# A change to a kernel

A Trainium2 kernel in raw Bass. Each change is traced through the code before it is run; then its result is given, and at the end why.

## The inputs

From the reference program:

~~~python
D_MODEL = 1024
BATCH = 1
SEQ = 256
DEPTH = 1
ATTN_HEADS = 8
ATTN_KV_HEADS = 2
ATTN_GROUP = ATTN_HEADS // ATTN_KV_HEADS
ATTN_HEAD_DIM = 64
ATTN_WIDTH = ATTN_HEADS * ATTN_HEAD_DIM
KV_WIDTH = ATTN_KV_HEADS * ATTN_HEAD_DIM
WINDOW = 128
ATTN_BLOCK = 128
HGRN_HEADS = 4
HGRN_DK = 128
HGRN_DV = 128
HGRN_WIDTH = HGRN_HEADS * HGRN_DK
HGRN_V_WIDTH = HGRN_HEADS * HGRN_DV
HGRN_CHUNK = 32
N_BRANCHES = 2
IN_WIDTH = ATTN_WIDTH + 2 * KV_WIDTH + 2 * HGRN_WIDTH + 2 * HGRN_V_WIDTH + N_BRANCHES * D_MODEL
PEER_HEADS = 8
PEER_N_KEYS = 128
PEER_N_EXPERTS = PEER_N_KEYS * PEER_N_KEYS
PEER_KEY_DIM = 128
PEER_TOPK = 16
PEER_TOKEN_BLOCK = 128
EPS = 1e-6
MASK_VALUE = -1e30
N_MEM = 256
D_MIX = D_MODEL
D_A = D_MIX // 4
D_B = D_MIX // 4
D_C = D_MIX // 2
H_A = 4
H_B = 4
H_C = 4
DH_A = D_A // H_A
DH_B = D_B // H_B
DH_C = D_C // H_C
CHUNK = 128
CONV_B = 31
CONV_C = 4
CONV_F = 3
N_XHEADS = 4
DH_X = D_MODEL // N_XHEADS
D_FF = ((8 * D_MODEL // 3 + 255) // 256) * 256
def setup_inputs(seed=0):
    out = dict(first_inputs(seed))
    for name, value in second_inputs(seed + 1).items():
        if name != "x":
            out[name + "_2"] = value
    return out
def setup_inputs(seed=0):
    import zlib
    import numpy as np
    out = dict(_drawn_inputs(seed))
    spreads = {}
    factors = {'hgrn_lb_logits': 3.351,
     'norm_mix_g_2': 2.989,
     'b_igate_2': 64.0,
     'ln_a_g_2': 8.0,
     'ln_a_b_2': 8.0,
     'conv_b_b_2': 4.061,
     'gn_b_g_2': 8.0,
     'gn_b_b_2': 8.0,
     'conv_c_b_2': 3.574,
     'hn_c_g_2': 7.824,
     'skip_c_2': 8.0,
     'norm_x_g_2': 8.0,
     'norm_mem_g_2': 8.0,
     'norm_ffn_g_2': 11.962,
     'conv_f_b_2': 17.227,
     'final_g_2': 7.844}
    for name, (base, spread) in spreads.items():
        noise = np.random.default_rng([zlib.crc32(name.encode()), seed]).standard_normal(out[name].shape)
        drawn = base * np.exp(spread * noise) if base else spread * noise
        out[name] = __import__('jax').numpy.asarray(drawn.astype(out[name].dtype))
    for name, factor in factors.items():
        out[name] = (out[name] * factor).astype(out[name].dtype)
    return out
~~~

## The kernel

This version passes the check below. Parts that the changes do not touch are left out, as marked.

~~~python
from contextlib import ExitStack
import numpy as np
import concourse.bass as bass
from concourse import mybir
ALU = mybir.AluOpType
ACT = mybir.ActivationFunctionType
F32 = mybir.dt.float32
F32R = mybir.dt.float32r
BF16 = mybir.dt.bfloat16
F16 = mybir.dt.float16
U32 = mybir.dt.uint32
I32 = mybir.dt.int32
AX = mybir.AxisListType.X
P = 128
D = 1024
# ... lines 16 to 23 left out
NRAW = 4
NSPL = 3
OB = 8
OP = OB // 2
GATE_UP = 2.0 ** 15
NG = 32
NJ = P // NG
# ... lines 31 to 40 stand in the diff
    ("w_in_hi", 4),
    ("w_in_g", 16),
    ("w_ap", 4),
    ("w_hp", 4),
    ("w_out", 8),
    ("w_pq", 16),
    ("u", 128),
# ... lines 48 to 61 left out
KEEP = [
    ("ident", 128), ("g_mix", 8), ("g_ffn", 8), ("g_mix2", 8), ("g_x2", 8), ("g_mem2", 8), ("g_ffn2", 8),
    ("iota", 128), ("iota16", 16),
    ("cfw", 66), ("cfb", 22), ("pick", NG),
# ... lines 66 to 84 left out
BASE, NU = {}, 0
for _name, _k in STREAMS:
    BASE[_name] = NU
# ... lines 88 to 98 left out
        first[name] = len(last)
        for u in range(a, b, size):
            n[by] += 1
            last.append(BASE[name] + u + size - 1)
            freed.append((by, n[by]))
    return last, freed, first
PAIR_LAST, PAIR_FREED, PAIR = pair_table()
# ... lines 106 to 112 stand in the diff
    return BASE["w2_t"] + 6 <= slot < BASE["w2_t"] + 14
def low_table():
    out, n = [], {"lo_dve": 0, "lo_pool": 0}
    for i in range(NU):
        by = "lo_pool" if on_pool(i) else "lo_dve"
        n[by] += 1
        out.append((by, n[by]))
# ... lines 120 to 129 left out
U1_STEPS = (1,) * 13 + (2,)
SEMS = """
hi lo_dve lo_pool w acc0 acc1 acc2 ev_act ev_dve
n_sq n_sum n_rstd n_scaled n_scaled0 n_tr n_hi n_lo r_add r_part final half
sig lb_dve lb_act at_bias at_pe at_act at_dve hi_ev hg_pe hg_act hg_dve mg_sum mg_hi mg_lo
sc_pe sc_act rt_pe rt_act rt_dve g_og g_pe g_mul ca_hi ca_lo
wsT wg_hi wg_lo gr_pe gr_act gr_dve ma_pe ma_act ma_dve ma_pool mb_pe mb_act mb_dve mc_pe mc_act mc_dve
# ... lines 137 to 143 stand in the diff
        self.sem, self.n = sem, 0
    def __call__(self, ins):
        self.n += 1
        return ins.then_inc(self.sem, 1)
class Side:
    def __init__(self):
        self.lists, self.marks = [[], [], [], []], set()
# ... lines 151 to 166 left out
def build(nc, x, mem, wdram, keep_d, con0_d, con1_d, con2_d, keys_d, w2c_d, gf_d, gf2_d,
          gffn_d, utab, out):
    ctx = ExitStack()
    with ctx:
        def sb(name, n, dt=F32, c=ctx):
            return c.enter_context(nc.sbuf_tensor(name, [P, n], dt))
        def sem(name):
            return ctx.enter_context(nc.semaphore(name))
# ... lines 175 to 179 left out
        xres = sb("xres", 2048)
        hTh = sb("hTh", 2048, F32R)
        hTl = sb("hTl", 2048, F32R)
        small = sb("small", 256)
# ... lines 184 to 198 left out
            R1 = (sb("R1h", 4096, F32R, c), sb("R1l", 4096, F32R, c))
        with ExitStack() as c:
            A2 = sb("A2", 32768, c=c)
        with ExitStack() as c:
            R3 = (sb("R3h", 4096, F32R, c), sb("R3l", 4096, F32R, c))
            A3 = sb("A3", 24576, c=c)
        A4 = sb("A4", 8192)
# ... lines 206 to 212 stand in the diff
                             "s_mem", "s_out", "s_w0", "s_rest"))
        def pick(tile, at, table):
            def f(name, a=0, b=None):
                o, n = table[name]
                return tile[:, at + o + a:at + o + (n if b is None else b)]
            return f
        def t3(ap, a):
# ... lines 220 to 228 left out
        def a2(at, n):
            return A2[:, at:at + n]
# ... lines 231 to 234 left out
        K_ = pick(keep, 0, KOFF)
# ... lines 236 to 265 left out
        lbv = small[:, 16:20]
        omlb = small[:, 20:24]
        lbs = small[:, 24:48]
        ats = small[:, 64:96]
        decay = small[:, 128:160]
        mhalf = small[:, 250:251]
# ... lines 272 to 285 left out
        qT = t3(a2(11776, 4096), 16)
        sc_store = [a2(15872, 2048), a2(17920, 2048)]
        scw = a2(19968, 2048)
        cand = a2(22016, 2048)
        candw = a2(24064, 2048)
        oh2 = a2(28160, 2048)
        keys = a2(26112, 2048)
        val = a2(30208, 256)
        idx = a2(30464, 256)
        idxf = a2(30720, 256)
        best = a2(30976, 128)
        posu = a2(31104, 384)
        posf = a2(31488, 256)
        bex = scw[:, 256:384]
        sel_i = [scw[:, 0:128], scw[:, 128:256]]
        acts = t3(A2[:, 0:P * TD], P)
        hrep = a2(31744, 1024)
# ... lines 303 to 314 stand in the diff
            return t3((hTh, hTl)[part][:, :], 8)[:, n % 8, :]
        memx = a3(0, 2048)
        mscr = a3(2048, 2048)
        yT = two(sub(R3, 0, 2048), 8)
        mT = two(sub(R3, 2048, 4096), 8)
        assert 8192 + at0 + 2048 <= TD * 70 and 8192 + at0 + 4096 <= TD * 79
        C2 = pick(A3, 0, OFF2)
# ... lines 322 to 350 left out
        cols20 = small[:, 64:84]
        Rc, emc, wic = cols20[:, 0:8], cols20[:, 8:16], cols20[:, 16:20]
        hst = small[:, 84:132]
        hmv = t3(small[:, 132:148], 8)
        dn, hq, hs, hb = (small[:, o:o + 8] for o in (148, 156, 164, 208))
        stg = small[:, 176:208]
# ... lines 357 to 364 left out
        sx = small[:, 200:248]
# ... lines 366 to 375 left out
        def pe_program(e):
# ... lines 377 to 956 left out
            lin_T(BASE["u"], 62, hTv, KD, steps=U1_STEPS, c0=NG)
            side.drain()
            lin_T(BASE["u"] + 62, G_DENSE - 62, hTv, KD, c0=NG)
            side.lists[0] += [gates(0), gates(1)]
            lin_T(BASE["u"] + G_DENSE, P - G_DENSE, hTv, KD, c0=NG)
            for i in range(4):
                use(i)
            for n in range(128):
# ... lines 965 to 972 left out
                if m == 127:
                    e.wait_ge(s["pk_used"], 2 * NPK)
                    for h in range(2):
                        mm(banks[h][0:NG, :], K_("pick"), pk_acc[:, h * 512:(h + 1) * 512], False, False)
# ... lines 977 to 1055 left out
        def act_program(e):
# ... lines 1057 to 1059 left out
            def act(o, i, func, **kw):
                return e.activation(o, i, func, **kw)
            def hi(i):
# ... lines 1063 to 1067 left out
                act(W(i)[0], raw[i % NRAW][:, :], ACT.Copy).then_inc(s["hi"], 1)
            def squares(src, scratch, b, h):
                o = b * D + h * 512
                act(scratch[:, o:o + 512], src[:, o:o + 512], ACT.Square, scale=float(D ** -0.5),
                    accum_out=small[:, 4 * b + h:4 * b + h + 1]).then_inc(s["n_sq"], 1)
            def residual_squares(r, scratch, blocks=range(TB)):
                for b in blocks:
                    for h in range(2):
                        e.wait_ge(s["r_add"], 4 * r + 2 * b + h + 1)
                        squares(xres, scratch, b, h)
            def part_squares(r, scratch):
                for b, h, n in ((0, 0, 512), (0, 1, 512), (1, 0, 512), (1, 1, 256)):
# ... lines 1080 to 1084 left out
                    act(scratch[:, o:o + n], xres[:, o:o + n], ACT.Square, scale=float(D ** -0.5),
                        accum_out=small[:, 4 * b + h:4 * b + h + 1]).then_inc(s["n_sq"], 1)
            def scaled0(r, dst, n=4):
                e.wait_ge(s["n_rstd"], 2 * r + 1)
                for c in range(n):
                    act(dst[:, c * 256:c * 256 + 256], xres[:, c * 256:c * 256 + 256], ACT.Copy, scale=small[:, 2:3]
                        ).then_inc(s["n_scaled0"], 1)
            def norm_hi_tiles(j, gname, tiles=range(KD)):
                for k in tiles:
                    e.wait_ge(s["n_tr"], 8 * j + k + 1)
                    o = k // 4 * 256
                    act(hTv[0][:, k, :], banks[k % 4][:, o:o + 256], ACT.Copy, scale=K_(gname, k, k + 1)
                        ).then_inc(s["n_hi"], 1)
            def norm_hi(j, gname, dst, k2, bks=(0, 1, 2, 3)):
                e.wait_ge(s["n_tr"], 8 * j + 4 + k2 + 1)
                for kk in range(2):
                    k = 2 * k2 + kk
                    act(dst[0][:, k, :], banks[bks[k2]][:, kk * 256:(kk + 1) * 256], ACT.Copy,
                        scale=K_(gname, k, k + 1)).then_inc(s["n_hi"], 1)
# ... lines 1104 to 1123 left out
            def attention(blk):
# ... lines 1125 to 1130 left out
                for h in range((4, 3)[blk]):
                    act(Ev[:, h, :], Sv[:, h, :], ACT.Exp, bias=mx[:, h:h + 1], accum_out=sm_[:, h:h + 1])
                yield
                if blk:
                    for h in range(3, 6):
                        act(Ev[:, h, :], Sv[:, h, :], ACT.Exp, bias=mx[:, h:h + 1], accum_out=sm_[:, h:h + 1])
                    yield
                for h in range((4, 6)[blk], 8):
                    ins = act(Ev[:, h, :], Sv[:, h, :], ACT.Exp, bias=mx[:, h:h + 1], accum_out=sm_[:, h:h + 1])
# ... lines 1140 to 1144 left out
                for kv in range(2):
                    for a in range(blk + 1):
                        g = kv * (blk + 1) + a
                        e.wait_ge(s["at_pe"], p0 + 4 + g + 1)
                        act(pTv[kv][:, a, :, :], t3(banks[g][:, :], 4), ACT.Copy).then_inc(s["at_act"], 1)
                    yield
                e.wait_ge(s["at_pe"], p0 + 4 + 2 * (blk + 1) + 1)
                act(yaT[0][:, :, blk * P:(blk + 1) * P], t3(banks[(2, 0)[blk]][:, :], 4), ACT.Copy
                    ).then_inc(s["at_act"], 1)
                yield
            def hgrn():
# ... lines 1156 to 1164 left out
                act(h_kinv, h_b, ACT.Exp, scale=-1.0).then_inc(s["hg_act"], 1)
# ... lines 1166 to 1171 left out
                for b in range(TB):
                    e.wait_ge(s["hg_pe"], b + 3)
                    act(kdT[:, b], t3(banks[b][:, :], 4), ACT.Copy).then_inc(s["hg_act"], 1)
# ... lines 1175 to 1186 left out
                e.wait_ge(own.sem, own.n)
                act(h_b, h_b, ACT.Exp, scale=-0.5).then_inc(s["hg_act"], 1)
# ... lines 1189 to 1191 left out
                act(yhT[0].rearrange("p a b -> p (a b)"), yo, ACT.Copy).then_inc(s["hg_act"], 1)
# ... lines 1193 to 1216 left out
            def cut_acts(n):
# ... lines 1218 to 1222 left out
                act(cut(0, n)[:, NG:T], acts[:, n, :], ACT.Copy).then_inc(s["ca_hi"], 1)
# ... lines 1224 to 1236 left out
            def bridge():
# ... lines 1238 to 1240 left out
                for b in range(TB):
                    for h in range(2):
                        e.wait_ge(s["final"], 2 * b + h + 1)
                        squares(xres, scr3, b, h)
# ... lines 1245 to 1248 left out
            def gate_rows():
# ... lines 1250 to 1253 left out
                e.wait_ge(own.sem, own.n)
# ... lines 1255 to 1259 left out
                act(emm, mm_, ACT.Exp, scale=-1.0).then_inc(s["gr_act"], 1)
# ... lines 1261 to 1263 left out
            def mixer_a():
# ... lines 1265 to 1267 left out
                act(yT[0][:, 0:2, :], t3(vg, 2), ACT.Copy).then_inc(s["ma_act"], 1)
                side.marks.add("y_a")
                yield
            def mixer_b():
# ... lines 1272 to 1282 left out
                e.wait_ge(own.sem, own.n)
                act(conv_p, conv_p, ACT.Exp, scale=-0.5).then_inc(s["mb_act"], 1)
# ... lines 1285 to 1288 left out
                for j in range(2):
                    own(act(conv_o[:, j * T:(j + 1) * T], conv_o[:, j * T:(j + 1) * T], ACT.Silu,
                            bias=C2("gnb", j, j + 1), scale=C2("gng", j, j + 1)))
                e.wait_ge(own.sem, own.n)
                act(yT[0][:, 2:4, :], t3(conv_o, 2), ACT.Copy).then_inc(s["mb_act"], 1)
                side.marks.add("y_b")
                yield
            def mixer_c():
# ... lines 1297 to 1306 left out
                for q, dst in enumerate([qTm, kTm]):
                    for j in range(2):
                        e.wait_ge(s["mc_pe"], 2 * q + j + 1)
                        act(dst[:, 2 * j:2 * j + 2, :], t3(banks[2 * q + j][:, :], 2), ACT.Copy,
                            scale=float(np.float32(P ** -0.5)) if q == 0 else 1.0).then_inc(s["mc_act"], 1)
                    yield
                for b in range(TB):
                    e.wait_ge(s["mc_pe"], 5 + b)
                    act(vn1[:, b, :, 0:P], t3(banks[b][:, :], 4), ACT.Copy).then_inc(s["mc_act"], 1)
                e.wait_ge(s["mc_pe"], 7)
                act(knm, t3(banks[2][:, :], 4), ACT.Copy).then_inc(s["mc_act"], 1)
                for h in range(4):
                    act(xcv[:, h, :], xcv[:, h, :], ACT.Copy, scale=C2("skip", h, h + 1)).then_inc(s["mc_act"], 1)
                yield
                e.wait_ge(s["gr_dve"], 5)
                for h in range(4):
                    e.wait_ge(*((s["hd_pe"], 3), (s["hd_mask"], 1))[h // 2])
                    for c in range(2):
                        o = (h % 2) * 256 + c * P
                        ins = act(Em[:, h, c, :], banks[2 + h // 2][:, o:o + P], ACT.Exp, scale=-1.0,
# ... lines 1327 to 1329 left out
                for h in range(4):
                    e.wait_ge(s["hd_act"], h + 1)
                    act(ksc[:, h, :], knm[:, h, :], ACT.Copy, scale=Em[:, h, 0, P - 1:P]).then_inc(s["hd_act"], 1)
                yield
                for j in range(2):
                    e.wait_ge(s["hd_pe"], 4 + j)
                    act(cn[:, 2 * j:2 * j + 2, :], t3(banks[2 + j][:, 0:258], 2), ACT.Copy).then_inc(s["hd_act"], 1)
                yield
                for h in range(4):
                    e.wait_ge(s["hd_pe"], 6 + h)
                    act(comb[:, h, :], banks[h][:, 258:387], ACT.Copy, scale=wic[:, h:h + 1]).then_inc(s["hd_act"], 1)
# ... lines 1341 to 1344 left out
                for h in range(4):
                    act(hn[:, h, 0, :], banks[h][:, 0:P], ACT.Identity, scale=hs[:, h:h + 1], bias=hb[:, h:h + 1]
# ... lines 1347 to 1349 left out
                for j in range(2):
                    e.wait_ge(s["hd_dve"], 13 + j)
                    act(yT[0][:, 4 + 2 * j:6 + 2 * j, :], xcT[:, 2 * j:2 * j + 2, :], ACT.Copy).then_inc(s["hd_act"], 1)
# ... lines 1353 to 1355 left out
            def cross():
                for h2 in range(2):
                    while pair[0] - PAIR["w_xq"] < 2 * (h2 + 1):
                        yield
                    for b in range(TB):
# ... lines 1361 to 1363 left out
                        for q in range(2):
                            ins = act(p2[:, g, q, :], t3(banks[b][:, :], 2)[:, q, :], ACT.Exp, bias=nm[:, q:q + 1],
                                      scale=1.0 / 16.0, accum_out=sm_[:, q:q + 1])
                        ins.then_inc(s["cr_act"], 1)
                        yield
                    for b in range(TB):
                        e.wait_ge(s["cr_pe"], 6 * h2 + 3 + b)
                        act(pT2[:, :, 2 * h2:2 * h2 + 2, b * P:(b + 1) * P], t4(banks[2 + b][:, :], 2, 2), ACT.Copy
                            ).then_inc(s["cr_act"], 1)
                    yield
                    for i in range(2):
                        h = 2 * h2 + i
                        e.wait_ge(s["cr_pe"], 6 * h2 + 5 + i)
                        act(oT2[0][:, 2 * h:2 * h + 2, :], t3(banks[i][:, :], 2), ACT.Copy).then_inc(s["cr_act"], 1)
                        side.marks.add(f"o{h}")
                    yield
            def copy_to(dst, n0=0):
                return lambda n, pb: act(dst[:, n0 + n:n0 + n + 2, :], pb, ACT.Copy).then_inc(s["ev_act"], 1)
            for b, landed in enumerate([s_in, s_in2]):
                e.wait_ge(landed, 16)
                squares(xres, scr, b, 0)
            scaled0(0, scr, 2)
            e.wait_ge(s_w0, 16)
            act(W(0)[0][:, 0:512], raw[0][:, 0:512], ACT.Copy).then_inc(s["hi_half"], 1)
            e.wait_ge(s_raw[0], 16)
            act(W(0)[0][:, 512:UNIT], raw[0][:, 512:UNIT], ACT.Copy).then_inc(s["hi"], 1)
# ... lines 1390 to 1392 left out
            act(W(1)[0][:, 0:512], raw[1][:, 0:512], ACT.Copy).then_inc(s["hi_half"], 1)
            norm_hi_tiles(0, "g_mix", range(3, 6))
            act(W(1)[0][:, 512:UNIT], raw[1][:, 512:UNIT], ACT.Copy).then_inc(s["hi"], 1)
# ... lines 1396 to 1402 left out
            act(aqT[:, 4, :], banks[6][:, 0:256], ACT.Copy)
            act(av, banks[6][:, 256:512], ACT.Copy).then_inc(s["ev_act"], 1)
            pair[0] += 1
            def take_in(n, pb):
                dst, func = [(q_s, ACT.Silu), (f_s, ACT.Sigmoid), (hg_s, ACT.Copy)][n // 4]
# ... lines 1408 to 1413 left out
            for b in range(TB):
                e.wait_ge(s["w"], BASE["w_in_hi"] + 4)
                act(hi_s[:, b * 512:(b + 1) * 512], banks[5 + b][:, :], ACT.Copy).then_inc(s["hi_ev"], 1)
            def take_gate(n, pb):
                act(ga[:, n:n + 2, :] if n < 8 else gh[:, n - 8:n - 6, :], pb, ACT.Copy).then_inc(s["ev_act"], 1)
# ... lines 1419 to 1423 left out
            def merge_hi(n, pb=None):
                if n:
                    e.wait_ge(s["mg_sum"], n // 2)
                    act(mrg[0][:, n - 2:n, :], ga[:, n - 2:n, :], ACT.Copy).then_inc(s["mg_hi"], 1)
# ... lines 1428 to 1435 left out
            norm_hi_tiles(1, "g_ffn")
            lin_T(BASE["w_pq"], 16, copy_to(qT))
            for b in range(TB):
                for g in range(4):
                    e.wait_ge(s["sc_pe"], 4 * b + g + 1)
                    act(sc_store[b][:, g * 512:(g + 1) * 512], banks[g][:, :], ACT.Copy).then_inc(s["sc_act"], 1)
            def gelu(n0):
# ... lines 1443 to 1450 stand in the diff
            lin_T(BASE["u"], 62, gelu(0), steps=U1_STEPS)
            side.drain()
            def first_cuts(u):
# ... lines 1454 to 1464 stand in the diff
                if n == 126:
                    continue
                side.step()
                if n == MEM_AT:
                    side.lists[0].append(mem_norm())
            side.lists[0].append(bridge())
            hi(BASE["w_xk"] + 2)
# ... lines 1472 to 1481 left out
            act(wgp[0][:, :], C2("wgate"), ACT.Copy).then_inc(s["wg_hi"], 1)
            def take2(n0):
                def f(n, pb):
                    n += n0
                    dst, func = ((aT, ACT.Copy) if n < 2 else (gT, ACT.Sigmoid) if n < 4 else
                                 (xcT[:, n - 4:n - 2, :], ACT.Copy) if n < 8 else
                                 (ocT[:, n - 8:n - 6, :], ACT.Sigmoid) if n < 12 else (uT, ACT.Gelu))
# ... lines 1489 to 1500 left out
            act(vg, banks[4 + pair[0] % 3][:, :], ACT.Gelu).then_inc(s["ev_act"], 1)
# ... lines 1502 to 1505 left out
            for i in range(2):
                lin_A(BASE["w_xv"] + 4 * i, 4, pair=False)
                for b in range(TB):
                    e.wait_ge(s["w"], BASE["w_xv"] + 4 * i + 4)
                    act(v2[:, b * D + i * 512:b * D + i * 512 + 512], banks[((4, 5), (6, 7))[i][b]][:, :], ACT.Copy
# ... lines 1511 to 1529 left out
            def ffn_copy(n, pb):
# ... lines 1531 to 1534 left out
                act(gF[:, z:z + T], pb[:, 0, :], ACT.Copy).then_inc(s["ff_a"], 1)
            def ffn_rest(u):
                if u % 2 == 0 and 2 <= u < 46:
# ... lines 1538 to 1540 left out
                    act(gF[:, z:z + T], cF[:, z:z + T], ACT.Gelu, bias=K_("cfb", j, j + 1)).then_inc(s["ff_g"], 1)
                elif u % 2 and 3 <= u < 47:
# ... lines 1543 to 1545 left out
                    act(aF[0][:, j, :], cF[:, z:z + T], ACT.Copy).then_inc(s["ff_h"], 1)
# ... lines 1547 to 1552 left out
            for i in range(3):
# ... lines 1554 to 1561 left out
                act(z, z, ACT.Copy, scale=small[:, 4 * (i // 2) + 2:4 * (i // 2) + 3]).then_inc(s["f_act"], 1)
            e.wait_ge(s["f_act"], 3)
            e.dma_start(out[P:2 * P, 0:512], xg[:, D:D + 512]).then_inc(s_out, 16)
        def dve_program(e):
# ... lines 1566 to 1568 left out
            def again():
                e.wait_ge(own.sem, own.n)
            def ts(o, i, s1, s2, op0, op1=ALU.bypass):
                if s2 is None:
                    return e.tensor_scalar(o, i, s1, None, op0)
                return e.tensor_scalar(o, i, s1, s2, op0, op1)
            def tt(o, a, b, op):
                return e.tensor_tensor(o, a, b, op)
            def stt(o, a, z, b, op0, op1, **kw):
                return e.scalar_tensor_tensor(o, a, z, b, op0, op1, **kw)
# ... lines 1579 to 1583 left out
            def rms_sum(r, b):
                st = small[:, 4 * b:4 * b + 4]
                e.wait_ge(s["n_sq"], 4 * r + 2 * b if r else b + 1)
                ts(st[:, 3:4], st[:, 0:1], st[:, 1:2], EPS, ALU.add, ALU.add).then_inc(s["n_sum"], 1)
            def scaled(r, src, dst, b, part=range(4)):
                e.wait_ge(s["n_rstd"], 2 * r + b + 1)
                for c in part:
                    o = b * D + c * 256
                    ts(dst[:, o:o + 256], src[:, o:o + 256], small[:, 4 * b + 2:4 * b + 3], None, ALU.mult
# ... lines 1593 to 1596 left out
            def norm_lo(j, gname, dst, k2, bks=(0, 1, 2, 3)):
                e.wait_ge(s["n_hi"], 8 * j + 2 * k2 + 2)
                for kk in range(2):
                    k = 2 * k2 + kk
                    stt(dst[1][:, k, :], banks[bks[k2]][:, kk * 256:(kk + 1) * 256], K_(gname, k, k + 1),
                        dst[0][:, k, :].bitcast(F32), ALU.mult, ALU.subtract).then_inc(s["n_lo"], 1)
            def add(stage, b0, last, b, h):
                e.wait_ge(*((s["acc0"], ACC0[stage]), (s["acc1"], ACC1[stage]), (s["w"], last))[b * (h + 1)])
                o = b * D + h * 512
                tt(xres[:, o:o + 512], banks[b0 + 2 * b + h][:, :], xres[:, o:o + 512], ALU.add).then_inc(s["r_add"], 1)
# ... lines 1607 to 1612 left out
            def part_add_and_sum(stage, b0, last, r, scratch):
# ... lines 1614 to 1616 left out
                if r == 7:
                    e.wait_ge(s_gf2, 16)
                    for h in range(2):
                        c = slice(512 * h, 512 * h + 512)
                        e.wait_ge(s["r_add"], 4 * at + h + 1)
                        tt(xg[:, c], xres[:, c], gfin2[:, c], ALU.mult).then_inc(s["f_xg"], 1)
                add(stage, b0, last, 1, 0)
                rms_sum(r, 0)
                z = xres[:, D + 512:2 * D]
                e.wait_ge(s["acc2"], ACC2[stage])
                tt(z, banks[b0 + 3][:, :], z, ALU.add).then_inc(s["r_part"], 1)
                z = xres[:, D + 768:2 * D]
# ... lines 1629 to 1632 left out
                own(stt(scratch[:, D + 768:2 * D], z, 1.0 / D, z, ALU.mult, ALU.mult, accum_out=small[:, 8:9]))
                again()
                st = small[:, 4:8]
                e.wait_ge(s["n_sq"], 4 * r + 2)
                own(ts(small[:, 9:10], st[:, 0:1], st[:, 1:2], EPS, ALU.add, ALU.add))
                again()
                tt(st[:, 3:4], small[:, 8:9], small[:, 9:10], ALU.add).then_inc(s["n_sum"], 1)
            def part_norm(stage, b0, last, r, dst):
                part_add_and_sum(stage, b0, last, r, dst)
                scaled(r, xres, dst, 1)
            def norm_lo_tiles(j, gname, tiles=range(KD)):
                for k in tiles:
                    e.wait_ge(s["n_hi"], 8 * j + k + 1)
                    o = k // 4 * 256
                    stt(hTv[1][:, k, :], banks[k % 4][:, o:o + 256], K_(gname, k, k + 1), hTv[0][:, k, :].bitcast(F32),
                        ALU.mult, ALU.subtract).then_inc(s["n_lo"], 1)
            def residual_norm(stage, b0, last, r, dst):
                add_and_sum(stage, b0, last, r)
                scaled(r, xres, dst, 0)
                rms_sum(r, 1)
                scaled(r, xres, dst, 1)
            def final_scale(r, g, b):
                e.wait_ge(s["n_rstd"], 2 * r + b + 1)
                for h in range(2):
                    z = xres[:, b * D + h * 512:b * D + (h + 1) * 512]
                    stt(z, z, small[:, 4 * b + 2:4 * b + 3], g[:, h * 512:(h + 1) * 512], ALU.mult, ALU.mult
# ... lines 1659 to 1680 left out
            def conv(dst, src, w, taps):
                own(ts(dst, src, w(taps - 1), None, ALU.mult))
                for j in range(taps - 1):
                    z = taps - 1 - j
                    again()
                    ins = stt(dst[:, z:T], src[:, 0:T - z], w(j), dst[:, z:T], ALU.mult, ALU.add)
# ... lines 1687 to 1689 left out
            def attention(blk):
# ... lines 1691 to 1694 left out
                for h2 in range(4):
                    e.wait_ge(s["at_pe"], p0 + h2 + 1)
                    stt(Sv[:, 2 * h2:2 * h2 + 2, :], t3(banks[h2][:, :], 2)[:, :, 0:nk], 0.125,
# ... lines 1698 to 1706 left out
                ts(mx, mx, -1.0, None, ALU.mult).then_inc(s["at_dve"], 1)
# ... lines 1708 to 1725 left out
            def hgrn():
# ... lines 1727 to 1729 left out
                for h in range(4):
                    if h == 2:
                        yield
                    ts(f4[:, h, :], f4[:, h, :], omlb[:, h:h + 1], lbv[:, h:h + 1], ALU.mult, ALU.add
# ... lines 1734 to 1737 left out
                own(ts(f_s, f_s, -1.0, 1.0, ALU.mult, ALU.add))
# ... lines 1739 to 1771 left out
                for n in range(7):
# ... lines 1773 to 1776 left out
                    for h in range(4):
                        if n == 0:
                            ins = e.tensor_copy(hSv[:, h, 1, :], pb[:, h * P:(h + 1) * P])
                        else:
                            ins = stt(hSv[:, h, n + 1, :], hSv[:, h, n, :], decay[:, h * 8 + n:h * 8 + n + 1],
# ... lines 1782 to 1792 left out
                for z in range(2):
                    e.wait_ge(s["hg_pe"], 14 + z)
                    ts(h_b[:, z * 512:(z + 1) * 512], banks[1 + z][:, :], EPS, None, ALU.add).then_inc(s["hg_dve"], 1)
# ... lines 1796 to 1802 left out
                stt(yo, yo, C1("g_hgrn"), h_b, ALU.mult, ALU.mult).then_inc(s["hg_dve"], 1)
# ... lines 1804 to 1838 left out
            def routing(b):
# ... lines 1840 to 1859 left out
                ts(posu[:, 128:256].bitcast(U32), pall, 4, None, ALU.logical_shift_right)
                own(ts(posu[:, 256:384].bitcast(U32), pall, 15, None, ALU.bitwise_and))
# ... lines 1862 to 1897 left out
                own(ts(gt, gt, GATE_UP, None, ALU.mult))
# ... lines 1899 to 1902 left out
                if b == 0:
                    for j in range(NJ):
                        q, z = slice(NG * j, NG * j + NG), slice(NPK * j, NPK * j + NPK)
                        own(stt(pk_f[q, :], sel_i[1][0:NG, z], float(P), sel_i[0][0:NG, z], ALU.mult, ALU.add))
                        own(e.tensor_copy(pk_gate[q, :], bex[0:NG, z]))
                    again()
                    e.tensor_copy(pk_idx, pk_f).then_inc(s["pk_idx"], 1)
                yield
            def rep_h(j):
                q = slice(NG * j, NG * j + NG)
                if j == 0:
# ... lines 1914 to 1945 stand in the diff
                o1, o2 = t4(oh1[:, :], OP, P), og[:, :].rearrange("p (m j i r) -> p m j i r", m=OP, j=2, r=2)
                eq, io = t4(og_eq[:, :], OP, 64), t3(iota_b[:, :], P)
                gv = gate2[:, :].rearrange("p (m j r) -> p m j r", j=2, r=2)
                def build(g):
                    G, t = NGRP * half + g, NG + g * OB
                    if G:
                        e.wait_ge(s["g_pe"], G)
# ... lines 1953 to 1964 left out
                def weigh(g):
# ... lines 1966 to 1969 left out
                    stt(sl, banks[gate_bank(half, g)][:, :].rearrange("p (t i) -> p i t", t=OB), 1.0 / GATE_UP, sl,
# ... lines 1971 to 1978 left out
            def cut_acts(n):
# ... lines 1980 to 1982 left out
                if n == 2:
                    for z in (hTh, hTl):
                        own(e.memset(t3(z[:, :].bitcast(F32), 8)[:, :, 0:NG], 0.0))
                    again()
                tt(cut(1, n)[:, NG:T], acts[:, n, :], cut(0, n)[:, NG:T].bitcast(F32), ALU.subtract
# ... lines 1988 to 2001 left out
            def bridge():
# ... lines 2003 to 2011 left out
                scaled(4, xres, scr3, 0)
                yield
                scaled(4, xres, scr3, 1)
# ... lines 2015 to 2018 left out
            def gate_rows():
                yield
                e.wait_ge(s["gr_pe"], 1)
                own(ts(li, banks[0][0:4, 0:256], C2("bi")[0:4, :], None, ALU.add))
                ts(t0, banks[0][32:36, 0:256], C2("bf")[0:4, :], None, ALU.add).then_inc(s["gr_dve"], 1)
                e.wait_ge(s["gr_dve"], 1)
                own(ts(lf, t0, 0.0, None, ALU.min))
                own(ts(t1, t0, 0.0, None, ALU.max))
# ... lines 2027 to 2051 left out
                ts(t0[:, P:T], pm[:, P:T], -1.0, mm_[:, P - 1:P], ALU.mult, ALU.add).then_inc(s["gr_dve"], 1)
# ... lines 2053 to 2058 left out
            def mixer_a():
# ... lines 2060 to 2066 left out
                for z, o in zs:
                    again()
                    ts(o[:, 8:9], o[:, 7:8], LN_EPS, None, ALU.add).then_inc(s["ma_dve"], 1)
                yield
                for b, (z, o) in enumerate(zs):
                    e.wait_ge(s["ma_pool"], b + 1)
                    own(ts(z, z, o[:, 6:7], o[:, 9:10], ALU.subtract, ALU.mult))
# ... lines 2074 to 2094 left out
            def mixer_b():
# ... lines 2096 to 2104 left out
                for n in B_TAPS:
                    for z in range(z + 1, z + n + 1):
                        i = (30 - z) % 31
                        z %= 31
                        for j in range(2):
                            w = C2("cbw", 31 * j + i, 31 * j + i + 1)
                            e.wait_ge(own.sem, tap[j])
                            if z == 1:
                                ins = ts(acc[:, j, 1:T], aT[:, j, 0:T - 1], w, C2("cbb", j, j + 1), ALU.mult, ALU.add)
                            else:
                                ins = stt((out_ if z == 0 else acc)[:, j, z:T], aT[:, j, 0:T - z], w, acc[:, j, z:T],
# ... lines 2116 to 2127 left out
                ts(conv_p, banks[7][:, :], LN_EPS, None, ALU.add).then_inc(s["mb_dve"], 1)
# ... lines 2129 to 2139 left out
            def mixer_c():
                yield
                for j2 in range(2):
# ... lines 2143 to 2148 left out
                    for i in range(3, -1, -1):
                        z = 3 - i
                        for q in range(2):
                            j = 2 * j2 + q
                            o, w = banks[2 + j2][:, q * T:(q + 1) * T], C2("ccw", 4 * j + i, 4 * j + i + 1)
                            if z == 0:
                                ins = ts(o, xcT[:, j, :], w, None, ALU.mult)
                            else:
                                e.wait_ge(own.sem, tap[q])
                                ins = stt(o[:, z:T], xcT[:, j, 0:T - z], w, o[:, z:T], ALU.mult, ALU.add)
# ... lines 2159 to 2184 left out
                own(stt(hq, dn, -1.0, dn, ALU.mult, ALU.max))
# ... lines 2186 to 2196 left out
                ts(hq, hq, LN_EPS, None, ALU.add).then_inc(s["hd_dve"], 1)
# ... lines 2198 to 2201 left out
                stt(hb, hmv[:, :, 0], -1.0, hs, ALU.mult, ALU.mult).then_inc(s["hd_dve"], 1)
                e.wait_ge(s["hd_dve"], 8)
                for h in range(4):
                    ts(hn[:, h, 1, :], comb[:, h, 0:P], hs[:, 4 + h:5 + h], hb[:, 4 + h:5 + h], ALU.mult, ALU.add
# ... lines 2206 to 2210 left out
                for j in range(2):
                    e.wait_ge(s["hd_pe"], 10 + j)
                    for h in (2 * j, 2 * j + 1):
                        own(stt(xcT[:, h, :], banks[2 + j][:, (h % 2) * T:(h % 2 + 1) * T], C2("hng", h, h + 1),
# ... lines 2215 to 2227 left out
            def cross():
                for h2 in range(2):
                    while pair[0] - PAIR["w_xq"] < 2 * (h2 + 1):
                        yield
                    for b in range(TB):
# ... lines 2233 to 2237 left out
                        ts(nm, mx, -1.0 / 16.0, None, ALU.mult).then_inc(s["cr_dve"], 1)
# ... lines 2239 to 2252 left out
            for b, landed in enumerate([s_in, s_in2]):
                e.wait_ge(landed, 16)
                o = b * D + 512
                stt(scr[:, o:o + 512], xres[:, o:o + 512], 1.0 / D, xres[:, o:o + 512], ALU.mult, ALU.mult,
                    accum_out=small[:, 4 * b + 1:4 * b + 2]).then_inc(s["x_sq"], 1)
                e.wait_ge(s["x_sq"], b + 1)
                rms_sum(0, b)
            scaled(0, xres, scr, 0, (2, 3))
            scaled(0, xres, scr, 1)
# ... lines 2262 to 2282 left out
            own(ts(omlb, lbv, -1.0, 1.0, ALU.mult, ALU.add))
# ... lines 2284 to 2326 left out
            for z in first_cut:
                own(e.memset(t3(z[:, :].bitcast(F32), 2)[:, :, 0:NG], 0.0))
# ... lines 2329 to 2351 left out
            ts(t3(maskb, 4), C2("causal").unsqueeze(1).to_broadcast([P, 4, P]), NEG, -NEG, ALU.mult, ALU.add
# ... lines 2353 to 2412 left out
            z = xres[:, D + 512:2 * D]
            stt(z, z, small[:, 6:7], gfin2[:, 512:D], ALU.mult, ALU.mult).then_inc(s["final"], 1)
        def pool_program(e):
# ... lines 2416 to 2420 left out
                    h, l = W(i)
                    e.tensor_tensor(l, raw[i % NRAW][:, :], h.bitcast(F32), ALU.subtract).then_inc(s["lo_pool"], 1)
            def rstd(r, blocks=range(TB)):
                for b in blocks:
                    st = small[:, 4 * b:4 * b + 4]
                    e.wait_ge(s["n_sum"], 2 * r + b + 1)
                    e.tensor_tensor(st[:, 2:3], st[:, 3:4], mhalf, ALU.pow).then_inc(s["n_rstd"], 1)
# ... lines 2428 to 2447 stand in the diff
                e.tensor_tensor(hq, hq, mhalf.to_broadcast([P, 8]), ALU.pow).then_inc(s["hd_pool"], 1)
                yield
            def mixer_a():
                for b in range(TB):
                    o = stg[:, 16 * b:16 * b + 16]
                    e.wait_ge(s["ma_dve"], b + 1)
                    e.tensor_tensor(o[:, 9:10], o[:, 8:9], mhalf, ALU.pow).then_inc(s["ma_pool"], 1)
# ... lines 2455 to 2463 left out
            e.wait_ge(own.sem, own.n)
# ... lines 2465 to 2480 left out
                e.tensor_tensor(bias8[:, h * 256:(h + 1) * 256], bias8[:, h * 256:(h + 1) * 256], C0("wmask"), ALU.add
                                ).then_inc(s["at_bias"], 1)
            rstd(1)
            e.wait_ge(s["n_scaled"], 10)
            lo(BASE["w_pq"] + 1)
            units(BASE["u"], 128)
            for n in range(128):
# ... lines 2488 to 2496 stand in the diff
            lo(BASE["w_xk"] + 2)
            rstd(3)
            rstd(4)
            e.wait_ge(s_con2, 16)
            for h in range(4):
                e.tensor_tensor(wsT[:, h * P:(h + 1) * P], wsT[:, h * P:(h + 1) * P], C2("causal"), ALU.mult
                                ).then_inc(s["wsT"], 1)
# ... lines 2504 to 2518 left out
            e.tensor_tensor(xg[:, D:D + 512], xres[:, D:D + 512], gfin2[:, 0:512], ALU.mult).then_inc(s["f_xd"], 1)
            rstd(7, (1,))
        def sp_program(e):
# ... lines 2522 to 2536 left out
            e.dma_start(xres[:, 0:D], x[0:P, :]).then_inc(s_in, 16)
            e.dma_start(xres[:, D:2 * D], x[P:2 * P, :]).then_inc(s_in2, 16)
# ... lines 2539 to 2550 left out
            e.dma_start(hrep, gffn_d.partition_broadcast(P)).then_inc(s_gffn, 16)
# ... lines 2552 to 2570 left out
            e.dma_start(out[P:2 * P, 512:D], xres[:, D + 512:2 * D]).then_inc(s_out, 16)
# ... lines 2572 to 2594 left out
def shape_constants():
# ... lines 2596 to 2601 left out
    return {
# ... lines 2603 to 2608 left out
        "pick": i[:, None] % NG == np.arange(NG)[None, :],
# ... lines 2610 to 2703 left out
~~~

## The check

Each version is built for the chip and then run in the instruction-level simulator with its race detector on. The run must end, and the outputs must be finite and agree with the reference within bounds. A version can fail by a data race, a semaphore race, a deadlock, NaN or inf, wrong values, a read of memory that it has not written, or a refusal by the build. The simulator fills memory that was never written with NaN and refuses most reads of bytes that still belong to an earlier tile.

## Change 1, to the kernel above

~~~diff
--- before.py
+++ after.py
@@ -31,10 +31,10 @@
 NPK = P // NJ
 TD = T - NG
 NGRP = TD // OB
-EARLY = 12
+NBUF = 3
 G_DENSE = 70
-REP_AT, GATHER_AT, DOT_AT = 38, 44, 48
-GATHER_V, ACC_V = 56, 60
+REP_AT, GATHER_AT, MUL_AT, SUM_AT = 50, 60, 64, 65
+GATHER_V, SCALE_V, ACC_V = 40, 45, 46
 MEM_AT = 81
 STREAMS = [
     ("w_in_t", 18),
@@ -106,7 +106,7 @@
 def on_pool(i):
     slot = i - 2
     z = slot - BASE["u"]
-    if 0 <= z < GATHER_AT or (GATHER_AT <= z < 62 or 72 <= z < DOT_AT + 2 * NPK) and z % 2:
+    if 0 <= z < 62:
         return True
     if slot == BASE["w_xk"] or i in (BASE["w_pq"] + 1, BASE["w_up"] + 1):
         return True
@@ -137,7 +137,7 @@
 hd_pe hd_act hd_dve hd_pool mask xv_ev cr_pe cr_act cr_dve
 ff_a ff_c ff_g ff_h ff_lo
 own_act own_dve own_pool zeros x_sq hi_half lo_half lo_first f_xg f_xd f_act hd_mask
-pk_idx pk_used pk_act
+pk_idx pk_rep pk_mul pk_used pk_act pk_co pk_scaled
 """.split()
 class Own:
     def __init__(self, sem):
@@ -206,7 +206,7 @@
         R4 = (sb("R4h", 5632, F32R), sb("R4l", 5632, F32R))
         s = {n: sem(f"s_{n}") for n in SEMS}
         s_raw = [sem(f"s_raw{i}") for i in range(NRAW)]
-        s_pick = [sem(f"s_pick{i}") for i in range(6)]
+        s_pick = [sem(f"s_pick{i}") for i in range(NBUF)]
         s_gffn = sem("s_gffn")
         s_in, s_in2, s_keep, s_con0, s_con1, s_con2, s_keys, s_w2c, s_gf, s_gf2, s_mem, s_out, s_w0, s_rest = (
             sem(n) for n in ("s_in", "s_in2", "s_keep", "s_con0", "s_con1", "s_con2", "s_keys", "s_w2c", "s_gf", "s_gf2",
@@ -303,12 +303,10 @@
         pk_acc = hrep
         pk_idx = small[:, 16:16 + NPK].bitcast(U32)
         pk_gate, pk_dot, pk_co, pk_f = (small[:, o:o + NPK] for o in (48, 80, 112, 144))
-        def pk_slot(g):
-            return g % 3 if g < EARLY else 3 + g % 3
         def pk_buf(g):
-            return a2((26112, 27136, 16896, 28672, 29696, 30720)[pk_slot(g)], 1024)
+            return a2(28672 + 1024 * (g % NBUF), 1024)
         def pk_landed(g):
-            return s_pick[pk_slot(g)], 16 * ((g if g < EARLY else g - EARLY) // 3 + 1)
+            return s_pick[g % NBUF], 16 * (g // NBUF + 1)
         def cut(part, n):
             if n < 2:
                 return t3(first_cut[part][:, :], 2)[:, n, :]
@@ -1443,8 +1441,6 @@
                 def f(n, pb):
                     if TD * (n0 + n + 2) > 15872:
                         e.wait_ge(s["rt_dve"], 8)
-                    if TD * (n0 + n + 2) > 16896:
-                        e.wait_ge(s["pk_used"], EARLY)
                     act(acts[:, n0 + n:n0 + n + 2, :], pb[:, :, 0:TD], ACT.Gelu).then_inc(s["ev_act"], 1)
                 return f
             side.lists[0] += [routing(0), routing(1)]
@@ -1454,11 +1450,27 @@
                 if u == 64:
                     cut_acts(0)
                     cut_acts(1)
+                pick_sum(u + 62)
+            def pick_sum(u):
+                g, r = divmod(u - SUM_AT, 2)
+                if r == 0 and 0 <= g < NPK:
+                    e.wait_ge(s["pk_mul"], g + 1)
+                    z = pk_buf(g)
+                    act(z, z, ACT.Copy, accum_out=pk_dot[:, g:g + 1]).then_inc(s["pk_used"], 1)
+                if g == NPK and r == 0:
+                    e.wait_ge(s["pk_used"], NPK)
+                    act(pk_co, pk_dot, ACT.Gelu).then_inc(s["pk_act"], 1)
             lin_T(BASE["u"] + 62, 66, gelu(62), first_cuts)
-            e.wait_ge(s["pk_used"], NPK)
-            act(pk_co, pk_dot, ACT.Gelu).then_inc(s["pk_act"], 1)
             for n in range(128):
                 hi(BASE["v"] + n + 2)
+                pick_sum(P + n)
+                i, r = divmod(n - SCALE_V, 2)
+                if r == 0 and 0 <= i < NPK:
+                    if i == 0:
+                        e.wait_ge(s["pk_co"], 1)
+                    e.wait_ge(*pk_landed(NPK + i))
+                    z = pk_buf(NPK + i)
+                    act(z, z, ACT.Copy, scale=pk_co[:, i:i + 1]).then_inc(s["pk_scaled"], 1)
                 if n == 62:
                     side.drain()
                 cut_acts(n + 2)
@@ -1914,32 +1926,14 @@
                     e.wait_ge(s_gffn, 16)
                     e.wait_ge(s["r_add"], 4)
                     e.wait_ge(s["n_rstd"], 3)
-                own(stt(hrep[q, :], xres[0:NG, 0:D], small[0:NG, 2:3], hrep[q, :], ALU.mult, ALU.mult))
+                stt(hrep[q, :], xres[0:NG, 0:D], small[0:NG, 2:3], hrep[q, :], ALU.mult, ALU.mult).then_inc(s["pk_rep"], 1)
             def pick_u(u):
                 if REP_AT <= u < REP_AT + 2 * NJ and (u - REP_AT) % 2 == 0:
                     rep_h((u - REP_AT) // 2)
-                g, r = divmod(u - DOT_AT, 2)
-                if r == 0 and 0 <= g < NPK:
-                    if g == 0:
-                        again()
-                    e.wait_ge(*pk_landed(g))
-                    z = pk_buf(g)
-                    stt(z, z, 1.0, hrep, ALU.mult, ALU.mult, accum_out=pk_dot[:, g:g + 1]).then_inc(s["pk_used"], 1)
             def pick_v(n):
-                if n == ACC_V - 2:
+                if n == ACC_V - 4:
                     e.wait_ge(s["pk_act"], 1)
-                    own(tt(pk_co, pk_co, pk_gate, ALU.mult))
-                i, r = divmod(n - ACC_V, 2)
-                if r == 0 and 0 <= i < NPK:
-                    e.wait_ge(*pk_landed(NPK + i))
-                    again()
-                    z, c = pk_buf(NPK + i), pk_co[:, i:i + 1]
-                    if i == 0:
-                        ins = ts(pk_acc, z, c, None, ALU.mult)
-                    else:
-                        e.wait_ge(s["pk_used"], NPK + i)
-                        ins = stt(pk_acc, z, c, pk_acc, ALU.mult, ALU.add)
-                    ins.then_inc(s["pk_used"], 1)
+                    tt(pk_co, pk_co, pk_gate, ALU.mult).then_inc(s["pk_co"], 1)
             def gates(half):
                 lo64 = 64 * half
                 e.wait_ge(s["rt_dve"], 8)
@@ -2428,20 +2422,41 @@
             def gather(g):
                 if g == 0:
                     e.wait_ge(s["pk_idx"], 1)
-                if g == EARLY:
                     e.wait_ge(s["rt_dve"], 8)
-                if g >= 3 and not EARLY <= g < EARLY + 3:
-                    e.wait_ge(s["pk_used"], g - 2)
+                if g >= NBUF:
+                    e.wait_ge(s["pk_used"], g - NBUF + 1)
                 table, i = (utab, g) if g < NPK else (vtab, g - NPK)
                 e.indirect_dma_start(out=pk_buf(g), out_offset=None, in_=table,
                                      in_offset=bass.IndirectOffsetOnAxis(ap=pk_idx[:, i:i + 1], axis=0)
-                                     ).then_inc(s_pick[pk_slot(g)], 16)
+                                     ).then_inc(s_pick[g % NBUF], 16)
+            def picks(u):
+                g, r = divmod(u - GATHER_AT, 2)
+                if r == 0 and 0 <= g < NPK:
+                    gather(g)
+                g, r = divmod(u - MUL_AT, 2)
+                if r == 0 and 0 <= g < NPK:
+                    if g == 0:
+                        e.wait_ge(s["pk_rep"], NJ)
+                    e.wait_ge(*pk_landed(g))
+                    z = pk_buf(g)
+                    e.tensor_tensor(z, z, hrep, ALU.mult).then_inc(s["pk_mul"], 1)
+            def picks_v(n):
+                i, r = divmod(n - GATHER_V, 2)
+                if r == 0 and 0 <= i < NPK:
+                    gather(NPK + i)
+                i, r = divmod(n - ACC_V, 2)
+                if r == 0 and 0 <= i < NPK:
+                    e.wait_ge(s["pk_scaled"], i + 1)
+                    z = pk_buf(NPK + i)
+                    if i == 0:
+                        e.tensor_copy(pk_acc, z).then_inc(s["pk_used"], 1)
+                    else:
+                        e.wait_ge(s["pk_used"], NPK + i)
+                        e.tensor_tensor(pk_acc, z, pk_acc, ALU.add).then_inc(s["pk_used"], 1)
             def units(u0, n, steps=(1,)):
                 for i in range(u0, u0 + n):
                     lo(i + 2)
-                    g, r = divmod(i - BASE["u"] - GATHER_AT, 2)
-                    if r == 0 and 0 <= g < NPK:
-                        gather(g)
+                    picks(i - BASE["u"])
                     side.step(steps[(i + 1) % len(steps)])
             def mixer_c():
                 e.wait_ge(s["hd_dve"], 7)
@@ -2488,9 +2503,8 @@
                 lo(BASE["v"] + n + 2)
                 if n == 126:
                     continue
-                i, r = divmod(n - GATHER_V, 2)
-                if r == 0 and 0 <= i < NPK:
-                    gather(NPK + i)
+                picks(P + n)
+                picks_v(n)
                 side.step()
                 if n == MEM_AT:
                     side.lists[0].append(mem_norm())
~~~

### Trace

1. The hunks, in order.
   - Constants: `EARLY` goes; `NBUF = 3`; `REP_AT, GATHER_AT, MUL_AT, SUM_AT = 50, 60, 64, 65`; `GATHER_V, SCALE_V, ACC_V = 40, 45, 46`.
   - `on_pool`: Pool takes the low split for z in 0..61 of `u`, no alternate units after.
   - Semaphores: `pk_rep`, `pk_mul`, `pk_co`, `pk_scaled` added; `s_pick` shrinks from 6 to 3.
   - `pk_buf`/`pk_landed`: three slots in A2 from column 28672.
   - ACT: `gelu` loses its `pk_used` wait; `pick_sum` and a scaling pass are added.
   - DVE: `rep_h` increments `pk_rep`; dot and accumulate passes are removed; `pk_co` multiply moves to n = 42.
   - Pool: `gather` waits change; `picks` and `picks_v` do the products and the accumulation.
   - The Pool v loop calls `picks(P + n)` and `picks_v(n)`.

2. Sizes. `NG = 32`, `NJ = 4`, `NPK = 32`, `TD = 224`. `acts` covers A2 columns 0 to 128·224 = 28672. The slots cover 28672–29696, 29696–30720 and 30720–31744, and `hrep` covers 31744–32768. Do the slots touch `acts`? No, they start exactly where it ends, so the removed `gelu` wait for column 16896 protected slots that are no longer used.

3. The slots lie on routing scratch: `oh2` 28160–30208, `val`, `idx`, `idxf`, `best`, `posu`, `posf` up to 31744. Can a gather land before routing has finished there? `gather(0)` executes `e.wait_ge(s["pk_idx"], 1)` and then `e.wait_ge(s["rt_dve"], 8)`, and all later gathers follow it on the Pool queue. The value 8 is the one `gates` and `gelu` use for routing being over. This closes.

4. Does that wait at u = 60 stall the routing it needs? Before it, Pool has done `lo(i+2)` through unit 62 of `u`. The first `lin_T` has units 0 to 61, and `side.drain()` follows it, so the units needed by then have their low parts. No cycle shows in the printed lines.

5. `hrep`. DVE runs `rep_h(j)` at u = 50, 52, 54, 56 with `.then_inc(s["pk_rep"], 1)`, total 4. Pool's first product waits for `NJ` = 4. The DMA of `hrep` is covered by `s_gffn` in `rep_h(0)`. The old `again()` has been replaced by a cross-engine wait, which is enough since the reader is now Pool.

6. Trips in the u phase. Pool u = 60, 62, 64: gathers 0, 1, 2; at u = 64 also product 0 after `s_pick[0] >= 16`, making `pk_mul` 1. ACT u = 65: waits `pk_mul >= 1`, copies in place with `accum_out=pk_dot[:, 0:1]`, `pk_used` becomes 1. Pool u = 66: `gather(3)` waits `pk_used >= 1`, whose product was issued at u = 64, earlier on the Pool queue. So it proceeds. Middle, g = 16: gather at 92 waits `pk_used >= 14`, sum 13 belongs to product 13 at u = 90. Last: gather 31 at u = 122 waits 29, product 31 at 126, sum 31 at 127, which is u = 65 of the 66-unit `lin_T`. `pk_used` ends at 32.

7. Does the ACT callback see odd indices? The lin_T lines are left out; `ffn_rest(u)` branches on both parities, which suits one call per unit. At n = 1, `pick_sum(129)` gives g = 32, r = 0: wait `pk_used >= 32`, then `Gelu` into `pk_co`, `pk_act` = 1. The wait also covers the accumulator writes on ACT. DVE at n = 42 waits `pk_act`, multiplies by `pk_gate`, `pk_co` semaphore = 1.

8. Is `pk_used`, now raised by two engines, a semaphore race? ACT gives 1 to 32; Pool's increments follow `pk_scaled >= 1`, which follows `pk_co`, `pk_act` and `pk_used >= 32`. The chain orders the two sets, so each threshold belongs to one producer.

9. Operands. Pool's `tensor_tensor` and `tensor_copy` use SBUF only, as the Trainium skill's GPSIMD page demands. ACT `Copy` with a `[P, 1]` scale is an ordinary per-partition operand.

10. The v phase on Pool, by hand. `picks_v(n)` has two blocks in this order: first `gather(NPK + i)` with i from `n - GATHER_V`, then the accumulation with i from `n - ACC_V`.
    - n = 40: gather(32) waits `pk_used >= 32 - 3 + 1` = 30. Met.
    - n = 42: gather(33) waits 31. Met.
    - n = 44: gather(34) waits 32. Met after sum 31.
    - n = 46: `divmod(6, 2)` = (3, 0), so gather(35) waits `pk_used >= 35 - 3 + 1` = 33.

11. Who takes `pk_used` from 32 to 33? ACT sums stop at g = 31. The DVE increments were deleted. The remaining increment is Pool's `e.tensor_copy(pk_acc, z).then_inc(s["pk_used"], 1)` for i = 0, run when n = `ACC_V` = 46. That is the same n, and the second block stands after the gather block. The increment is therefore behind the wait in Pool's own instruction stream.

12. Can the copy get ahead of the wait? Both are on the Pool queue, which the Trainium skill's PSUM and TensorE pages describe as strict FIFO, and nothing in the code splits it. The semaphore stays at 32 with Pool waiting for 33. ACT does scale 0 at n = 45 and can reach scales 1 and 2 at n = 47 and 49, since gathers 33 and 34 were issued; scale 3 at n = 51 waits for gather 35, which is never issued. PE at m = 127 needs `pk_used >= 64`. Everything comes to a stop.

13. Contrast with the u phase: there the slot is freed by ACT for a product issued one visit earlier (u = 64 against u = 66), so the same gather-first order is harmless. In v the distance from `GATHER_V` to `ACC_V` is exactly three visits, equal to `NBUF`, and the freeing instruction is Pool's own.

14. Weighing. Steps 2 to 9 found no race or illegal operand in the printed lines. Step 11 is a self-wait on Pool at v trip 46, independent of timing and of data. The forecast is a hang there, before any output is complete.

Verdict before the run: it deadlocks (chance of passing: 2 in 100).

### Result

The version deadlocked.

~~~text
DeadlockException: Deadlock detected!
simulate(): machine quiescent with 33 timeline(s) still parked — deadlock:
  core 0 I-13699: parked on SemWait { wait: SyncWait { sync_type: semaphore, id: 143, ant_name: Some("s_ca_hi"), wait_mode: sem_ge_imm, wait_value: Some(54), wait_reg: None }, receive_overhead_ns: 7 }
  core 0 I-16382: parked on SemWait { wait: SyncWait { sync_type: semaphore, id: 200, ant_name: Some("s_pick2"), wait_mode: sem_ge_imm, wait_value: Some(192), wait_reg: None }, receive_overhead_ns: 8 }
  core 0 I-18044: parked on SemWait { wait: SyncWait { sync_type: semaphore, id: 190, ant_name: Some("s_pk_used"), wait_mode: sem_ge_imm, wait_value: Some(33), wait_reg: None }, receive_overhead_ns: 8 }
  core 0 I-573: parked on SemWait { wait: SyncWait { sync_type: semaphore, id: 101, ant_name: Some("s_lo_dve"), wait_mode: sem_ge_imm, wait_value: Some(190), wait_reg: None }, receive_overhead_ns: 0 }
  core 0 I-8028: parked on SemWait { wait: SyncWait { sync_type: semaphore, id: 144, ant_name: Some("s_ca_lo"), wait_mode: sem_ge_imm, wait_value: Some(54), wait_reg: None }, receive_overhead_ns: 29 }
[cut]
~~~

## Trying a fix

Steps 10 to 12 found it. The `s_pk_used` wait for 33 is `gather(35)` in `picks_v(46)`; the `s_pick2` wait for 192, 16·(35//3+1), is ACT's scale 3. Accumulation must precede the gather within each `picks_v`; the u phase needs no such swap.

~~~diff
--- before.py
+++ after.py
@@ -2442,7 +2442,4 @@
                     e.tensor_tensor(z, z, hrep, ALU.mult).then_inc(s["pk_mul"], 1)
             def picks_v(n):
-                i, r = divmod(n - GATHER_V, 2)
-                if r == 0 and 0 <= i < NPK:
-                    gather(NPK + i)
                 i, r = divmod(n - ACC_V, 2)
                 if r == 0 and 0 <= i < NPK:
@@ -2454,4 +2451,7 @@
                         e.wait_ge(s["pk_used"], NPK + i)
                         e.tensor_tensor(pk_acc, z, pk_acc, ALU.add).then_inc(s["pk_used"], 1)
+                i, r = divmod(n - GATHER_V, 2)
+                if r == 0 and 0 <= i < NPK:
+                    gather(NPK + i)
             def units(u0, n, steps=(1,)):
                 for i in range(u0, u0 + n):
~~~

At n = 46 + 2i Pool accumulates slot i, raising `pk_used` to 33 + i, exactly what `gather(35 + i)` then waits for. Scale i comes at ACT trip 45 + 2i, whose gather was issued earlier. The last accumulation, n = 108, gives 64 for PE. The new cross-engine wait at each even trip could meet a left-out wait, and later races were never reached, but the printed chains order every slot's reuse. Chance of passing: 85 in 100.

The patched version passed the check.

The run confirms that accumulating first removes the self-wait and that the v phase completes in the simulator; the patched version was not run on a chip. The patch cures the fault and adds no order that the gathers did not need, since from gather 35 on each needs that accumulation anyway. The forecast's "new cross-engine wait at each even trip" is inexact: `e.wait_ge(s["pk_scaled"], i + 1)` was already there, at even trips 46 to 108 alone, and now precedes the gather at even trips 46 to 102; no gather follows it at 104 to 108.

## Why change 1 failed

The deciding rule is that a wait cannot be met by an increment that stands later in the waiting engine's own stream when no other engine can raise the count. Before the change the freeing increments came from DVE's `pick_v`, so Pool could stand at a gather while DVE freed the slot. A chip would hang too, since by the code no other engine can raise the count to 33.

The trace in hindsight. The trace's forecast was right, and by the true cause. Steps 10 and 11 decided it. Step 7 rests on the left-out body of `lin_T` for one callback per unit, and step 4 rests partly on unprinted lines as well. The stop inside the v loop shows that no earlier hang came of either. The passing run of the patched version clears the u phase and the slot reuse in the simulator; the patch keeps the constants and changes just the order of the two blocks within a trip.

To carry over. When one engine both issues a gather into a rotating buffer and executes the instruction that frees its slot, find the trip where the free count is first demanded and check that the freeing instruction stands earlier in that engine's own program, including the order of blocks within one trip.
